# A change to a kernel

A Trainium2 kernel in raw Bass. Each change is traced through the code before it is run; then its result is given, and at the end why.

## The inputs

From the reference program:

~~~python
D_MODEL = 1024
BATCH = 1
SEQ = 512
DEPTH = 1
HEAD_DIM = 64
SB_HEADS = 8
SA_HEADS = 8
SA_KV_HEADS = 2
IDX_HEADS = 8
IDX_DIM = 32
TOPK_MAX = 256
Q_BLOCK = 128
D_FF = 4 * D_MODEL
EPS = 1e-6
SB_W = SB_HEADS * HEAD_DIM
SA_QW = SA_HEADS * HEAD_DIM
SA_KVW = SA_KV_HEADS * HEAD_DIM
IDX_QW = IDX_HEADS * IDX_DIM
SPLIT_SIZES = (SB_W, SB_W, SB_W, SA_QW, SA_KVW, SA_KVW, IDX_QW, IDX_DIM, IDX_HEADS, D_MODEL, D_MODEL)
PROJ_W = SB_W * 3 + SA_QW + 2 * SA_KVW + IDX_QW + IDX_DIM + IDX_HEADS + 2 * D_MODEL
kernel_name = "hybrid_stickbreak_dsa_gated_block"
_drawn_inputs = setup_inputs
def setup_inputs(seed: int = 0) -> dict:
    key = jax.random.key(seed)
    ks = jax.random.split(key, 16)
    L = DEPTH
    def nrm(k, shape, fan_in):
        return jax.random.normal(k, shape, jnp.float32) * (fan_in ** -0.5)
    def gain(k, shape):
        return 1.0 + 0.02 * jax.random.normal(k, shape, jnp.float32)
    return {
        "x": jax.random.normal(ks[0], (BATCH, SEQ, D_MODEL), jnp.float32),
        "norm_mix": gain(ks[1], (L, D_MODEL)),
        "w_in": nrm(ks[2], (L, D_MODEL, PROJ_W), D_MODEL),
        "q_norm_sb": gain(ks[3], (L, HEAD_DIM)),
        "k_norm_sb": gain(ks[4], (L, HEAD_DIM)),
        "q_norm_sa": gain(ks[5], (L, HEAD_DIM)),
        "k_norm_sa": gain(ks[6], (L, HEAD_DIM)),
        "w_branch_sb": nrm(ks[7], (L, SB_W, D_MODEL), SB_W),
        "w_branch_sa": nrm(ks[8], (L, SA_QW, D_MODEL), SA_QW),
        "w_out": nrm(ks[9], (L, D_MODEL, D_MODEL), D_MODEL),
        "norm_mlp": gain(ks[10], (L, D_MODEL)),
        "w_ff1": nrm(ks[11], (L, D_MODEL, D_FF), D_MODEL),
        "w_ff2": nrm(ks[12], (L, D_FF, D_MODEL), D_FF),
    }
def setup_inputs(seed=0):
    import zlib
    import numpy as np
    out = dict(_drawn_inputs(seed))
    spreads = {}
    factors = {'q_norm_sb': 8.0, 'k_norm_sb': 8.0, 'q_norm_sa': 8.0, 'k_norm_sa': 8.0, 'norm_mlp': 3.367}
    for name, (base, spread) in spreads.items():
        noise = np.random.default_rng([zlib.crc32(name.encode()), seed]).standard_normal(out[name].shape)
        drawn = base * np.exp(spread * noise) if base else spread * noise
        out[name] = __import__('jax').numpy.asarray(drawn.astype(out[name].dtype))
    for name, factor in factors.items():
        out[name] = (out[name] * factor).astype(out[name].dtype)
    return out
~~~

## The kernel

This version passes the check below. Parts that the changes do not touch are left out, as marked.

~~~python
from contextlib import ExitStack
import concourse.bass as bass
from concourse import mybir
ALU = mybir.AluOpType
ACT = mybir.ActivationFunctionType
AX = mybir.AxisListType
F32 = mybir.dt.float32
F32R = mybir.dt.float32r
I32 = mybir.dt.int32
BF16 = mybir.dt.bfloat16
P = 128
S = 512
D = 1024
FF = 4 * D
TB = S // P
KD = D // P
HD = 64
SBH = 8
SAH, SAKV = 8, 2
GQ = SAH // SAKV
IXH, IXD = 8, 32
TOPK = min(256, S // 4)
EPS = 1e-6
MASKED = -1e30
TAKEN = -3e38
C_QSB, C_KSB, C_VSB, C_QSA, C_KVI = 0, 512, 1024, 1536, 2048
C_KW = 2560
C_GATE = 2600
RAW, CUT, SLAB = 4, 2, 2048
GROUPS = [C_KVI, C_QSB, C_KSB, C_QSA, C_VSB]
KVI, QSB, KSB, QSA, VSB = range(5)
SL_PROJ = 0
SL_GATE = SL_PROJ + 2 * len(GROUPS)
SL_BR = SL_GATE + 8
SL_OUT = SL_BR + 4
SL_FF = SL_OUT + 4
FG = 4
SL_END = SL_FF + 8 * FG
ZCOL = [0, 512, 1024, 896]
ZW = 1280
WARM = (8, 27)
def block_kernel(nc, x, norm_mix, w_in, q_norm_sb, k_norm_sb, q_norm_sa, k_norm_sa,
                 w_branch_sb, w_branch_sa, w_out, norm_mlp, w_ff1, w_ff2, out):
    ctx = ExitStack()
    with ctx:
        def sb(name, shape, dt, where=ctx):
            return where.enter_context(nc.sbuf_tensor(name, shape, dt))
        def sem(name):
            return ctx.enter_context(nc.semaphore(name))
        raw = sb("raw", [P, RAW, SLAB], F32)
        cut_hi = sb("cut_hi", [P, CUT, SLAB], F32R)
        cut_lo = sb("cut_lo", [P, CUT, SLAB], F32R)
        a_hi = sb("a_hi", [P, KD, S], F32R)
        a_lo = sb("a_lo", [P, KD, S], F32R)
        gates = sb("gates", [P, 16, S], F32)
        qz_sb = sb("qz_sb", [P, SBH, S], F32)
        oT_sb = qz_sb[:, 0::2, :]
        qT_sa = sb("qT_sa", [P, 4, S], F32)
# ... lines 59 to 69 left out
        w_tok = sb("w_tok", [P, TB, IXH], F32)
# ... lines 71 to 86 left out
        lg = sb("lg", [P, 2, ZW], F32, early)
        sp_hi = sb("sp_hi", [P, ZW], F32R, early)
        sp_lo = sb("sp_lo", [P, ZW], F32R, early)
# ... lines 90 to 96 left out
        late.close()
        def slot(j, n=1):
            return gates[:, j:j + n, :].rearrange("p a b -> p (a b)")
        x_tok = gates[:, 0:8, :].rearrange("p (m a) b -> p m (a b)", m=TB)
        xres = x_tok
        SQ = 8
        def rows_t(u):
            return slot((10 if u < 8 else 12) + u % 2)
        xn2 = [slot(8, 2), slot(10, 2)]
        ff_sq, ff_relu = [slot(12), slot(13)], [slot(14), slot(15)]
        tok = [slot(0), slot(1)]
        qixT = [slot(3), slot(4)]
        kw_sb = slot(6)
        kz_ix = gates[:, 12:16, :]
        kw_raw = lg[:, 0, 0:320].rearrange("p (k c) -> p k c", k=KD)
        gain_rows = lg[0:20, 0, 384:512]
        kw_hi, kw_lo = (t[:, 0:320].rearrange("p (k c) -> p k c", k=KD) for t in (sp_hi, sp_lo))
        rel = [slot(7), slot(8)]
        MOFF = [0, 128, 384, 768]
        topmask = [topm[:, MOFF[b]:MOFF[b] + (b + 1) * P] for b in range(TB)]
        weights = [gates[:, a:a + 3, :].rearrange("p a b -> p (a b)")[:, 0:ZW] for a in (8, 11)]
        lg_flat = lg[:, :, :].rearrange("p a b -> p (a b)")
        sa_s = [lg_flat[:, j * S:(j + 1) * S] for j in range(4)]
        sa_bias = [qz_sb[:, 2 * j + 1, :] for j in range(4)]
        pT = [kv_sb[:, j].rearrange("p a b -> p (a b)").rearrange("p (g i r t) -> p g i r t", g=SAKV, i=4, r=2)
              for j in range(2)]
        ps = ctx.enter_context(nc.psum_tensor("ps", [P, 8 * S], F32))
        def bank(j, a=0, b=S):
            return ps[:, j * S + a:j * S + b]
# ... lines 126 to 135 left out
        nt_done, nt_gained, nt_hi, nt_cut = sem("nt_done"), sem("nt_gained"), sem("nt_hi"), sem("nt_cut")
        proj_done, sq_done, ss_done, hr_done = sem("proj_done"), sem("sq_done"), sem("ss_done"), sem("hr_done")
        proj_out, tr_done, tr_out = sem("proj_out"), sem("tr_done"), sem("tr_out")
        kix_done, kix_out, kix_rep, wT_done, w_ready = sem("kix_done"), sem("kix_out"), sem("kix_rep"), sem("wT_done"), sem("w_ready")
        rel_done, relu_done, score_done, causal_done, mask_ready, kix_zero, q_zero = sem("rel_done"), sem("relu_done"), sem("score_done"), sem("causal_done"), sem("mask_ready"), sem("kix_zero"), sem("q_zero")
        mask0 = sem("mask0")
        z_done, ln_done, sp_done, tri_done, a_done, av_done, osb_out = (sem(n) for n in (
            "z_done", "ln_done", "sp_done", "tri_done", "a_done", "av_done", "osb_out"))
# ... lines 144 to 153 left out
        def rows(w, r0, nk, c0, nc_):
            return w[r0:r0 + nk * P, c0:c0 + nc_].rearrange("(k p) c -> p k c", p=P)
# ... lines 156 to 178 left out
        def slab_arrived(i):
            n = sum(len(slab_source(j)) for j in range(i % RAW, i + 1, RAW))
            return raw_in[i % RAW], 16 * n
# ... lines 182 to 197 left out
        def cut_slot(i, part, k, nk):
            w = SLAB // nk
            slab = part[:, i % CUT, :]
            if i == SL_FF:
                slab = cut3_hi if part is cut_hi else cut3_lo
            return slab[:, k * w:(k + 1) * w]
        def act_cut(i, part=0, parts=1):
            if part == 0:
                nc.scalar.wait_ge(*slab_arrived(i))
                if i >= CUT and i != SL_FF:
                    nc.scalar.wait_ge(*slab_used(i - CUT))
            w = SLAB // parts
            cut = nc.scalar.activation(cut_slot(i, cut_hi, part, parts), raw[:, i % RAW, part * w:(part + 1) * w], ACT.Copy)
            if part == parts - 1:
                cut.then_inc(hi_done, 1)
        def dve_cut(i, part=0, parts=1):
            nc.vector.wait_ge(hi_done, i + 1)
            w = SLAB // parts
            cut = nc.vector.tensor_tensor(cut_slot(i, cut_lo, part, parts), raw[:, i % RAW, part * w:(part + 1) * w],
                                          cut_slot(i, cut_hi, part, parts).bitcast(F32), ALU.subtract)
            if part == parts - 1:
                cut.then_inc(lo_done, 1)
        def stationary_weights(i, k, nk, col, dst, rhs_hi, rhs_lo, start, stop):
            w_hi = cut_slot(i, cut_hi, k, nk)[:, col:col + P]
            w_lo = cut_slot(i, cut_lo, k, nk)[:, col:col + P]
            nc.tensor.matmul(dst, w_hi, rhs_hi, start=start, stop=False)
            nc.tensor.matmul(dst, w_hi, rhs_lo, start=False, stop=False)
            return nc.tensor.matmul(dst, w_lo, rhs_hi, start=False, stop=stop)
        def moving_weights(i, k, dst, l_hi, l_lo, start, stop):
            w_hi, w_lo = cut_slot(i, cut_hi, k, 4), cut_slot(i, cut_lo, k, 4)
            nc.tensor.matmul(dst, l_hi, w_hi, start=start, stop=False)
            nc.tensor.matmul(dst, l_hi, w_lo, start=False, stop=False)
            return nc.tensor.matmul(dst, l_lo, w_hi, start=False, stop=stop)
        def sa_head(n):
            r, g = divmod(n % 8, SAKV)
            return GQ * g + r
        block = ctx.enter_context(nc.Block())
        @block.sync
        def _(sp):
            def load(i):
                if i >= RAW:
                    sp.wait_ge(lo_done, i - RAW + 1)
                for p0, np_, nk, src in slab_source(i):
                    dst = raw[p0:p0 + np_, i % RAW, :].rearrange("p (k c) -> p k c", k=nk)
                    sp.dma_start(dst, src).then_inc(raw_in[i % RAW], 16)
            sp.dma_start(x_tok[:, 0, :], x_d[0:P, :]).then_inc(x_in[0], 16)
            sp.dma_start(gain_rows[0:8, :], norm_mix[0].rearrange("(a b) -> a b", b=P)).then_inc(gains_in, 16)
            sp.dma_start(gain_rows[8:16, :], norm_mlp[0].rearrange("(a b) -> a b", b=P)).then_inc(gains_in, 16)
            for j, g in enumerate((q_norm_sb, k_norm_sb, q_norm_sa, k_norm_sa)):
                sp.dma_start(gain_rows[16 + j:17 + j, :].rearrange("o (a b) -> o a b", b=HD),
                             g.unsqueeze(1).to_broadcast([1, 2, HD])).then_inc(gains_in, 16)
            load(0)
            sp.dma_start(x_tok[:, 1, :], x_d[P:2 * P, :]).then_inc(x_in[1], 16)
            load(1)
            for m in range(2, TB):
                sp.dma_start(x_tok[:, m, :], x_d[m * P:(m + 1) * P, :]).then_inc(x_in[m], 16)
            sp.dma_start(kw_raw, rows(win, 0, 8, C_KW, 40)).then_inc(kw_in, 16)
            for i in range(2, 6):
                load(i)
            sp.wait_ge(kix_zero, 1)
            sp.wait_ge(kix_out, 1)
            for q in range(4):
                sp.dma_start(kz_ix[32 * q:32 * q + 32, q, :], kw_sb[0:IXD, :]).then_inc(kix_rep, 16)
            for i in range(6, SL_OUT + 4):
                load(i)
            for m in range(TB):
                sp.wait_ge(mg_cut, 4 * (m // 2) + 4)
                sp.dma_start(xres[:, m, :], x_d[m * P:(m + 1) * P, :]).then_inc(x2_in[m], 16)
            for i in range(SL_OUT + 4, SL_END):
                load(i)
            for n in range(2):
                for m in range(TB):
                    sp.wait_ge(f2_out, 8 * (FG - 1) + 4 * n + m + 1)
                    sp.dma_start(out[0, m * P:(m + 1) * P, n * 512:(n + 1) * 512],
                                 xres[:, m, n * 512:(n + 1) * 512]).then_inc(y_out, 16)
            sp.wait_ge(y_out, 16 * 8)
        @block.gpsimd
        def _(pool):
            count = [0]
            def link(ins):
                count[0] += 1
                ins.then_inc(pool_self, 1)
                pool.wait_ge(pool_self, count[0])
# ... lines 281 to 291 left out
            def rows_rsqrt(m):
                pool.wait_ge(row_sq, m + 1)
                link(pool.tensor_scalar(row_ms[:, m:m + 1], row_ss[:, m:m + 1], 1.0 / D, EPS, ALU.mult, ALU.add))
                pool.tensor_tensor(row_r[:, m:m + 1], row_ms[:, m:m + 1], minus_half[:, 0:1],
                                   ALU.pow).then_inc(row_ready, 1)
# ... lines 297 to 299 left out
            for g in range(4):
                nh = 2 if g == KVI else 8
                for m in range(TB):
                    if g == KVI and m == 2:
                        pool.memset(kz_ix, 0.0).then_inc(kix_zero, 1)
                        pool.memset(kz_sa[:, :, :], 0.0).then_inc(q_zero, 1)
                    if g == QSB and m:
                        pool.wait_ge(score_done, 8 * m)
                        diag = topmask[m][:, m * P:(m + 1) * P]
                        pool.affine_select(out=diag, in_=diag, compare_op=ALU.is_ge, fill=MASKED, base=0,
                                           pattern=[[-1, P]], channel_multiplier=1).then_inc(causal_done, 1)
                    pool.wait_ge(ss_done, n_norm + 1)
                    j = n_norm % 2
# ... lines 313 to 316 left out
                if g == KVI:
                    pool.memset(qz_sb[:, :, :], 0.0).then_inc(q_zero, 1)
                if g == QSB:
                    link(pool.iota(dist_i, pattern=[[-1, S]], base=S - P, channel_multiplier=1))
# ... lines 321 to 325 left out
            for n in range(32):
# ... lines 327 to 330 left out
                if n % 8 == 0:
                    if b:
                        pool.wait_ge(mask_ready, b)
                    link(pool.tensor_scalar(bias, dist[:, (3 - b) * P:S], -0.5, None, ALU.mult))
                    pool.tensor_tensor(bias, bias, topmask[b], ALU.add).then_inc(bias_done, 1)
# ... lines 336 to 349 left out
        def _(act):
            A = nc.scalar.activation
            def norm_square(m, src, junk):
                A(junk, src, ACT.Square, accum_out=row_ss[:, m:m + 1]).then_inc(row_sq, 1)
            def norm_hi(u, dst):
                m, hf = divmod(u % 8, 2)
                act.wait_ge(nt_gained, u + 1)
                A(dst[:, 4 * hf:4 * hf + 4, m * P:(m + 1) * P],
                  rows_t(u).rearrange("p (a b) -> p a b", a=4), ACT.Copy).then_inc(nt_hi, 1)
# ... lines 359 to 377 left out
            for j in (16, 18):
                A(gain[:, j:j + 1], gain[:, j:j + 1], ACT.Copy, scale=HD ** -0.5).then_inc(gain_ready, 1)
            act.wait_ge(kw_in, 16)
            A(kw_hi, kw_raw, ACT.Copy).then_inc(kw_hi_done, 1)
            def square(n):
                g, m = divmod(n, TB)
                act.wait_ge(proj_done, n + 1)
                if n >= 1:
                    act.wait_ge(ss_done, n)
                w = P if g == KVI else S
                A(slot(2)[:, 0:w], bank(m, 0, w), ACT.Square).then_inc(sq_done, 1)
            def turned(n):
                g, m = divmod(n, TB)
                act.wait_ge(tr_done, n + 1)
                b, t = 4 + n % 2, slice(m * P, (m + 1) * P)
                if g == KVI:
                    for q in range(2):
                        p = slice(64 * q, 64 * q + 64)
                        A(kz_sa[p, q, t], bank(b, 0, P)[p, :], ACT.Copy, scale=gain[p, 19:20])
                    A(qixT[0][:, t], bank(b, P, 2 * P), ACT.Copy)
                    A(qixT[1][:, t], bank(b, 2 * P, 3 * P), ACT.Copy).then_inc(tr_out, 1)
                elif g == QSB:
                    for q in range(2):
                        p = slice(64 * q, 64 * q + 64)
                        ins = A(qz_sb[p, q::2, t], bank(b)[p, :].rearrange("p (a b) -> p a b", a=4), ACT.Copy,
                                scale=gain[p, 16:17])
                    ins.then_inc(tr_out, 1)
                else:
                    dst, gj = {KSB: (kT_sb, 17), QSA: (qT_sa, 18)}[g]
                    A(dst[:, :, t], bank(b).rearrange("p (a b) -> p a b", a=4), ACT.Copy,
                      scale=gain[:, gj:gj + 1]).then_inc(tr_out, 1)
            for g in range(5):
                if g == KVI:
                    for m in range(3):
                        square(m)
                else:
                    if g == QSB:
                        act.wait_ge(gain_ready, 3)
                        act.wait_ge(q_zero, 1)
                    if g == KSB:
                        act.wait_ge(q_zero, 2)
                    for m in range(TB):
                        turned(4 * (g - 1) + m)
                if g != QSB:
                    act_cut(2 * g + 2)
                if g == QSB:
                    act.wait_ge(wT_done, 1)
                    A(w_tok[:, :, :], bank(7, 0, TB * IXH).rearrange("p (a b) -> p a b", a=TB), ACT.Copy,
                      scale=IXH ** -0.5).then_inc(w_ready, 1)
                    for u in range(24):
                        w = (u // 8 + 2) * P
                        act.wait_ge(rel_done, u + 1)
                        if u >= 2:
                            act.wait_ge(score_done, u - 1)
                        A(rel[u % 2][:, 0:w], bank(6 + u % 2, 0, w), ACT.Relu, scale=IXD ** -0.5).then_inc(relu_done, 1)
                        if u == 1:
                            act_cut(2 * g + 2)
                        if u % 6 == 5 and u < 18:
                            square(4 * g + u // 6)
                if g < 4:
                    for m in range(3 if g in (KVI, QSB) else 0, TB):
                        square(4 * g + m)
                act_cut(2 * g + 3)
            def zset(h):
                return ps[:, 3 * (h % 2) * S:3 * (h % 2) * S + ZW]
            def log_part(h):
                act.wait_ge(z_done, h + 1)
                if h >= 2:
                    act.wait_ge(tri_done, h - 1)
                buf = lg[:, h % 2, :]
                A(buf, zset(h), ACT.Abs).then_inc(act_self, 1)
                act.wait_ge(act_self, 2 * h + 1)
                A(buf, buf, ACT.Exp, scale=-1.0).then_inc(act_self, 1)
                act.wait_ge(act_self, 2 * h + 2)
                A(buf, buf, ACT.Ln, bias=1.0).then_inc(ln_done, 1)
            def gate_out(f):
                act.wait_ge(gate_done, f + 1)
                A(gates[:, f, :], bank(7), ACT.Exp, scale=-1.0).then_inc(gate_exp, 1)
            glns = [0]
            def gate_sigmoid(f):
                act.wait_ge(gate_exp, f + 1)
                A(gates[:, f, :], gates[:, f, :], ACT.Ln, bias=1.0).then_inc(gate_ln, 1)
                glns[0] += 1
                act.wait_ge(gate_ln, glns[0])
                A(gates[:, f, :], gates[:, f, :], ACT.Exp, scale=-1.0).then_inc(gsb_ready if f < 8 else gsa_ready, 1)
            log_part(0)
            for h in range(SBH):
# ... lines 465 to 527 left out
            def ff1_hidden(c):
                act.wait_ge(f1_done, c + 1)
                A(ff_relu[c % 2], bank(6 + c % 2), ACT.Relu).then_inc(f1_relu, 1)
                act.wait_ge(f1_sq, c + 1)
                A(a_hi[:, c % KD, :], ff_sq[c % 2], ACT.Copy).then_inc(f1_hi, 1)
# ... lines 533 to 541 left out
        def _(dve):
            count = [0]
            def link(ins):
                count[0] += 1
                ins.then_inc(dve_self, 1)
                dve.wait_ge(dve_self, count[0])
            V = nc.vector
# ... lines 549 to 554 left out
            def norm_scale(m, dst, src):
                dve.wait_ge(row_ready, m + 1)
                V.tensor_scalar(dst, src, row_r[:, m:m + 1], None, ALU.mult).then_inc(row_scaled, 1)
            def norm_gain(u, g0):
                hf = u % 2
                dve.wait_ge(nt_done, u + 1)
                if u >= 2:
                    dve.wait_ge(nt_cut, u - 1)
                V.tensor_tensor(rows_t(u).rearrange("p (a b) -> p a b", a=4),
                                bank(4 + u % 2).rearrange("p (a b) -> p a b", a=4),
                                gain[:, g0 + 4 * hf:g0 + 4 * hf + 4].unsqueeze(2).to_broadcast([P, 4, P]),
                                ALU.mult).then_inc(nt_gained, 1)
            def norm_lo(u, hi, lo):
                m, hf = divmod(u % 8, 2)
                at = (slice(None), slice(4 * hf, 4 * hf + 4), slice(m * P, (m + 1) * P))
                dve.wait_ge(nt_hi, u + 1)
                V.tensor_tensor(lo[at], rows_t(u).rearrange("p (a b) -> p a b", a=4), hi[at].bitcast(F32),
                                ALU.subtract).then_inc(nt_cut, 1)
            def norm_block(m, g0, hi, lo):
                for u in (2 * m, 2 * m + 1):
                    norm_gain(u, g0)
                for u in (2 * m, 2 * m + 1):
                    norm_lo(u, hi, lo)
# ... lines 578 to 589 left out
            def topk_steps():
                for b in range(1, TB):
                    dve.wait_ge(causal_done, b)
                    for r in range(TOPK // 8):
                        link(V.max(best8[:, :], topmask[b]))
                        link(V.match_replace(out=topmask[b], in_to_replace=best8[:, :], in_values=topmask[b],
                                             imm_value=TAKEN))
                        yield
                    V.tensor_scalar(topmask[b], topmask[b], TAKEN * 0.5, MASKED, ALU.is_gt, ALU.mult).then_inc(mask_ready, 1)
                    yield
            steps = topk_steps()
            def topk(n):
                for _ in range(n):
                    next(steps, None)
            def head_sums(n):
                g, m = divmod(n, TB)
                nh = 2 if g == KVI else 8
                dve.wait_ge(sq_done, n + 1)
                if n >= 2:
                    dve.wait_ge(hr_done, n - 1)
                V.tensor_reduce(head_ss[:, n % 2, 0:nh], slot(2)[:, 0:nh * HD].rearrange("p (h d) -> p h d", d=HD),
                                AX.X, ALU.add).then_inc(ss_done, 1)
            def head_scaled(n):
                g, m = divmod(n, TB)
                nh = 2 if g == KVI else 8
                if n >= 2:
                    dve.wait_ge(tr_done, n - 1)
                dve.wait_ge(hr_done, n + 1)
                r = head_r[:, n % 2, 0:nh]
                if g == KVI:
                    V.tensor_copy(v_sa[:, m, :], bank(m, P, 2 * P))
                    V.tensor_copy(tok[n % 2][:, P:3 * P], bank(m, 2 * P, 4 * P))
                if g == QSA:
                    V.tensor_tensor(tok[n % 2].rearrange("p (r g d) -> p g r d", g=2, d=HD),
                                    bank(m).rearrange("p (g r d) -> p g r d", g=2, d=HD),
                                    r.rearrange("p (g r) -> p g r", g=2).unsqueeze(3).to_broadcast([P, 2, 4, HD]),
                                    ALU.mult).then_inc(proj_out, 1)
                else:
                    V.tensor_tensor(tok[n % 2][:, 0:nh * HD].rearrange("p (h d) -> p h d", d=HD),
                                    bank(m, 0, nh * HD).rearrange("p (h d) -> p h d", d=HD),
                                    r.unsqueeze(2).to_broadcast([P, nh, HD]), ALU.mult).then_inc(proj_out, 1)
            for g in range(5):
                if g == KVI:
                    head_sums(0)
                    head_scaled(0)
                    head_sums(1)
                    head_scaled(1)
                    head_sums(2)
                if g != QSB:
                    dve_cut(2 * g + 2)
                if g == QSB:
                    dve.wait_ge(w_ready, 1)
                    for u in range(24):
                        b, h = u // 8 + 1, u % 8
                        dve.wait_ge(relu_done, u + 1)
                        src, wgt = rel[u % 2][:, 0:(b + 1) * P], w_tok[:, b, h:h + 1]
                        if h == 0:
                            V.tensor_scalar(topmask[b], src, wgt, None, ALU.mult).then_inc(score_done, 1)
                        else:
                            dve.wait_ge(score_done, u)
                            V.scalar_tensor_tensor(out=topmask[b], in0=src, scalar=wgt, in1=topmask[b],
                                                   op0=ALU.mult, op1=ALU.add).then_inc(score_done, 1)
                        if u == 1:
                            dve_cut(2 * g + 2)
                        if u % 6 == 5 and u < 18:
                            head_sums(4 * g + u // 6)
                        if u in (9, 15):
                            head_scaled(4 * g + u // 6 - 1)
                if g < 4:
                    if g == KVI:
                        dve.wait_ge(kix_done, 1)
                        V.tensor_copy(kw_sb[0:40, :], bank(6)[0:40, :]).then_inc(kix_out, 1)
                    for m in range(2 if g in (KVI, QSB) else 0, TB):
                        if g > QSB or m == 3:
                            head_sums(4 * g + m)
                        if g >= KSB:
                            topk(1)
                        head_scaled(4 * g + m)
                else:
                    for m in range(TB):
                        dve.wait_ge(proj_done, 16 + m + 1)
                        V.tensor_copy(v_sb[:, m, :], bank(m)).then_inc(proj_out, 1)
                        topk(1)
# ... lines 673 to 675 left out
            def zset(h):
                return ps[:, 3 * (h % 2) * S:3 * (h % 2) * S + ZW]
            def softplus(h):
                buf = lg[:, h % 2, :]
                dve.wait_ge(ln_done, h + 1)
                link(V.scalar_tensor_tensor(out=buf, in0=zset(h), scalar=0.0, in1=buf, op0=ALU.max, op1=ALU.add))
                if h >= 1:
                    dve.wait_ge(tri_done, h)
                link(V.tensor_copy(sp_hi[:, :], buf))
                V.tensor_tensor(sp_lo[:, :], buf, sp_hi[:, :].bitcast(F32), ALU.subtract).then_inc(sp_done, 1)
            def sa_values_out(u):
                b, rp = divmod(u, 2)
                dve.wait_ge(pv_done, u + 1)
                V.tensor_copy(qT_sa[:, 2 * rp:2 * rp + 2, b * P:(b + 1) * P],
                              bank(4 + u % 2, 0, 2 * P).rearrange("p (a b) -> p a b", a=2)).then_inc(osa_out, 1)
            def sa_logits(n):
                w, j = (n // 8 + 1) * P, n % 4
                dve.wait_ge(s_done, n + 1)
                dve.wait_ge(bias_done, n + 1)
                dve.wait_ge(tri_done, 7 if n < 2 else 8)
                if n >= 4:
                    dve.wait_ge(pt_done, n - 3)
                V.tensor_tensor_reduce(out=sa_s[j][:, 0:w], in0=bank(n % 2, 0, w), in1=sa_bias[j][:, 0:w],
                                       scale=-1.0, scalar=3.0e38, op0=ALU.add, op1=ALU.min,
                                       accum_out=snmax[:, j:j + 1]).then_inc(smax_done, 1)
            def pair_out(c):
                dve.wait_ge(av_done, c + 1)
                V.tensor_copy(oT_sb[:, c, :], bank(6)).then_inc(osb_out, 1)
# ... lines 704 to 746 left out
            def add_to_x(n, m):
                part = xres[:, m, n * 512:(n + 1) * 512]
                return V.tensor_tensor(part, bank(m), part, ALU.add)
# ... lines 750 to 764 left out
            def ff1_square(c):
                dve.wait_ge(f1_relu, c + 1)
                if c >= 2:
                    dve.wait_ge(f1_cut, c - 1)
                V.scalar_tensor_tensor(out=ff_sq[c % 2], in0=bank(6 + c % 2), scalar=0.0, in1=ff_relu[c % 2],
                                       op0=ALU.max, op1=ALU.mult).then_inc(f1_sq, 1)
# ... lines 771 to 784 left out
        def _(pe):
            T = nc.tensor
            def norm_turn(m, src):
                pe.wait_ge(row_scaled, m + 1)
                for hf in range(2):
                    u = 2 * m + hf
                    if u >= 2:
                        pe.wait_ge(nt_gained, u - 1)
                    for k in range(4):
                        t = T.transpose(bank(4 + u % 2, k * P, (k + 1) * P),
                                        src[:, (4 * hf + k) * P:(4 * hf + k + 1) * P], ident[:, :])
                    t.then_inc(nt_done, 1)
            def keep_warm(n):
                for _ in range(n):
                    T.matmul(bank(6), ident_b, cold_b[:, :], start=True, stop=True)
# ... lines 800 to 803 left out
            T.transpose(bank(7, 0, 20), gain_rows[:, :], ident[0:20, 0:20]).then_inc(gain_t, 1)
            def slab_ready(i):
                pe.wait_ge(lo_done, i + 1)
            def project_part(g, half, m, between=None):
                for k in range(4):
                    kk, t = 4 * half + k, slice(m * P, (m + 1) * P)
                    mm = moving_weights(SL_PROJ + 2 * g + half, k, bank(m), a_hi[:, kk, t], a_lo[:, kk, t],
                                        start=(kk == 0), stop=(kk == 7))
                    if between is not None and k < 3:
                        between(2 * k)
                        between(2 * k + 1)
                return mm
            def project(g, half):
                slab_ready(SL_PROJ + 2 * g + half)
                for m in range(TB):
                    if half == 0:
                        pe.wait_ge(proj_out, 4 * (g - 1) + m + 1)
                    mm = project_part(g, half, m)
                    if half == 1:
                        mm.then_inc(proj_done, 1)
                    elif m == TB - 1:
                        mm.then_inc(half_done, 1)
                    if half == 0:
                        turn(4 * (g - 1) + m)
            def turn(n):
                g, m = divmod(n, TB)
                pe.wait_ge(proj_out, n + 1)
                if n >= 2:
                    pe.wait_ge(tr_out, n - 1)
                for k in range(3 if g == KVI else 4):
                    t = T.transpose(bank(4 + n % 2, k * P, (k + 1) * P), tok[n % 2][:, k * P:(k + 1) * P], ident[:, :])
                t.then_inc(tr_done, 1)
# ... lines 836 to 838 left out
            for m in range(TB):
# ... lines 840 to 845 left out
                if m == 1:
                    norm_turn(2, x_tok[:, 2, :])
                project_part(KVI, 1, m).then_inc(proj_done, 1)
                if m == 1:
                    norm_turn(3, x_tok[:, 3, :])
            pe.wait_ge(kw_cut, 1)
            for k in range(KD):
                T.matmul(bank(6)[0:40, :], kw_hi[:, k, :], a_hi[:, k, :], start=(k == 0), stop=False)
                T.matmul(bank(6)[0:40, :], kw_hi[:, k, :], a_lo[:, k, :], start=False, stop=False)
                mm = T.matmul(bank(6)[0:40, :], kw_lo[:, k, :], a_hi[:, k, :], start=False, stop=(k == KD - 1))
            mm.then_inc(kix_done, 1)
            def index_weights():
                pe.wait_ge(kix_out, 1)
                for m in range(TB):
                    t = T.transpose(bank(7, m * IXH, (m + 1) * IXH), kw_sb[32:40, m * P:(m + 1) * P], ident[32:40, 32:40])
                t.then_inc(wT_done, 1)
                pe.wait_ge(tr_out, 4)
                pe.wait_ge(kix_rep, 64)
                pe.wait_ge(w_ready, 1)
            def index_logits(u):
                b, h = u // 8 + 1, u % 8
                if u >= 2:
                    pe.wait_ge(relu_done, u - 1)
                T.matmul(bank(6 + u % 2, 0, (b + 1) * P), qixT[h // 4][:, b * P:(b + 1) * P],
                         kz_ix[:, h % 4, 0:(b + 1) * P], start=True, stop=True).then_inc(rel_done, 1)
            for g in range(1, 5):
                project(g, 0)
                if g == QSB:
                    index_weights()
                    slab_ready(3)
                    for m in range(TB):
                        project_part(g, 1, m, lambda o: index_logits(6 * m + o)).then_inc(proj_done, 1)
                else:
                    project(g, 1)
            def zt(h, i, t0=None):
                t0 = i if t0 is None else t0
                a = 3 * (h % 2) * S + ZCOL[i]
                return ps[:, a + (t0 - i) * P:a + (4 - i) * P]
            def logits(h):
                c = h // 2
                if h >= 2:
                    pe.wait_ge(a_done, h - 1)
                for i in range(4):
                    T.matmul(zt(h, i), kT_sb[:, c, i * P:(i + 1) * P], qz_sb[:, h, i * P:S],
                             start=(i != 3), stop=False, skip_group_check=True)
                    mm = T.matmul(zt(h, i)[:, 0:P], ident_b, mask_b, start=False, stop=False, skip_group_check=True)
                mm.then_inc(z_done, 1)
            def sum_later(h):
                pe.wait_ge(sp_done, h + 1)
                for i in range(4):
                    for j in range(i, 4):
# ... lines 897 to 901 left out
                        for part in (sp_hi, sp_lo):
                            mm = T.matmul(zt(h, i, j), tri_r if i == j else ones_r, part[:, a:a + (4 - j) * P],
                                          start=False, stop=False, skip_group_check=True)
                mm.then_inc(tri_done, 1)
            def weighted_values(c):
                pe.wait_ge(a_done, 2 * c + 2)
                if c >= 1:
                    pe.wait_ge(osb_out, c)
                for i in range(4):
                    for h in (2 * c, 2 * c + 1):
                        p0 = 64 * (h % 2)
                        mm = T.matmul(bank(6, i * P, S)[p0:p0 + 64, :], v_sb[:, i, h * HD:(h + 1) * HD],
                                      weights[h % 2][:, ZCOL[i]:ZCOL[i] + (4 - i) * P], start=(i == 0), stop=(i == 3),
                                      skip_group_check=True)
                mm.then_inc(av_done, 1)
            def gate(f, k0=0, k1=KD):
                i = SL_GATE + f // 2
                if k0 == 0:
                    slab_ready(i)
                    if f >= 1:
                        pe.wait_ge(gate_exp, f)
                for k in range(k0, k1):
                    mm = stationary_weights(i, k, KD, (f % 2) * P, bank(7), a_hi[:, k, :], a_lo[:, k, :],
                                            start=(k == 0), stop=(k == KD - 1))
                if k1 == KD:
                    mm.then_inc(gate_done, 1)
            def sa_scores(n):
                b = n // 8
                r, g = divmod(n % 8, SAKV)
                if n >= 2:
                    pe.wait_ge(smax_done, n - 1)
                T.matmul(bank(n % 2, 0, (b + 1) * P), qT_sa[:, r, b * P:(b + 1) * P],
                         kz_sa[:, g, 0:(b + 1) * P], start=True, stop=True).then_inc(s_done, 1)
# ... lines 935 to 953 left out
            def sa_turn(n):
                b = n // 8
                pe.wait_ge(pn_done, n + 1)
                if n >= 2:
                    pe.wait_ge(pt_out, n - 1)
                for i in range(b + 1):
                    t = T.transpose(bank(2 + n % 2, i * P, (i + 1) * P), sa_s[n % 4][:, i * P:(i + 1) * P], ident[:, :])
                t.then_inc(pt_done, 1)
            def sa_values(u):
                b = u // 2
                pe.wait_ge(pt_out, 4 * u + 4)
                if u >= 2:
                    pe.wait_ge(osa_out, u - 1)
                for i in range(b + 1):
                    for g in range(SAKV):
                        mm = T.matmul(bank(4 + u % 2, 0, 2 * P)[64 * g:64 * g + 64, :], v_sa[:, i, 64 * g:64 * g + 64],
                                      pT[u % 2][:, g, i], start=(i == 0), stop=(i == b))
                mm.then_inc(pv_done, 1)
# ... lines 972 to 1000 left out
            def out_part(n, half, m):
                for k in range(4):
                    kk, t = 4 * half + k, slice(m * P, (m + 1) * P)
                    if n == 0 and m == 0:
                        pe.wait_ge(mg_cut, kk + 1)
                    mm = moving_weights(SL_OUT + 2 * n + half, k, bank(m), a_hi[:, kk, t], a_lo[:, kk, t],
                                        start=(kk == 0), stop=(kk == 7))
                return mm
# ... lines 1009 to 1027 left out
            def ff1_part(c, t0, t1):
                for k in range(KD):
                    mm = stationary_weights(SL_FF + 8 * (c // 8) + c % 8 // 2, k, KD, (c % 2) * P,
                                            bank(6 + c % 2, t0, t1), b_hi[:, k, t0:t1], b_lo[:, k, t0:t1],
                                            start=(k == 0), stop=(k == KD - 1))
                return mm
# ... lines 1034 to 1069 left out
_INS = ["x", "norm_mix", "w_in", "q_norm_sb", "k_norm_sb", "q_norm_sa", "k_norm_sa",
        "w_branch_sb", "w_branch_sa", "w_out", "norm_mlp", "w_ff1", "w_ff2"]
_OUTS = [((1, S, D), "float32")]
def kernel(**inputs):
# ... lines 1074 to 1079 left out
    for name in _INS:
        a = _np.ascontiguousarray(inputs[name])
        arrays[f"in_{name}_dram"] = a
        args.append(nc.dram_tensor(f"in_{name}_dram", a.shape, _mybir.dt.from_np(a.dtype), kind="ExternalInput").ap())
    for i, (shape, dtype) in enumerate(_OUTS):
        dt = _mybir.dt.from_np(_np.dtype(dtype))
        args.append(nc.dram_tensor(f"out_{i}_dram", shape, dt, kind="ExternalOutput").ap())
# ... lines 1087 to 1091 left out
~~~

## The check

Each version is built for the chip and then run in the instruction-level simulator with its race detector on. The run must end, and the outputs must be finite and agree with the reference within bounds. A version can fail by a data race, a semaphore race, a deadlock, NaN or inf, wrong values, a read of memory that it has not written, or a refusal by the build. The simulator fills memory that was never written with NaN and refuses most reads of bytes that still belong to an earlier tile. The race detector takes semaphore waits and drains, with what follows from them, as order. Queue order serves between TensorE's matmuls and transposes, except in the row-tile case below; on another engine it does not order a compute instruction's write after an earlier compute instruction's read, whatever the distance. It also counts as data races, when nothing orders them, two engines on one PSUM bank and 32-partition quadrant, reads included; two matmuls from different row tiles of one tiling mode into one bank and quadrant; and two Pool instructions in which different Q7 cores both read or both write the same 16 partitions, the cores being counted from each operand's start partition. A wait on an engine's compute instruction covers its earlier compute instructions. Most reads of SBUF or PSUM bytes last written under another tensor's name are refused, padding included.

## Change 1, to the kernel above

~~~diff
--- before.py
+++ after.py
@@ -52,6 +52,12 @@
         cut_lo = sb("cut_lo", [P, CUT, SLAB], F32R)
         a_hi = sb("a_hi", [P, KD, S], F32R)
         a_lo = sb("a_lo", [P, KD, S], F32R)
+        stacks = ExitStack()
+        sb("below_k_stack", [P, 5, S], F32, stacks)
+        k_stack = sb("k_stack", [P, S], F32R, stacks)
+        sb("below_q_stack", [P, 2, S], F32, stacks)
+        q_stack = sb("q_stack", [P, IXH, S], F32R, stacks)
+        stacks.close()
         gates = sb("gates", [P, 16, S], F32)
         qz_sb = sb("qz_sb", [P, SBH, S], F32)
         oT_sb = qz_sb[:, 0::2, :]
@@ -105,17 +111,18 @@
         xn2 = [slot(8, 2), slot(10, 2)]
         ff_sq, ff_relu = [slot(12), slot(13)], [slot(14), slot(15)]
         tok = [slot(0), slot(1)]
-        qixT = [slot(3), slot(4)]
         kw_sb = slot(6)
-        kz_ix = gates[:, 12:16, :]
+        lg_flat = lg[:, :, :].rearrange("p a b -> p (a b)")
+        q_parts = [t[:, 0:2 * S].rearrange("p (a b) -> p a b", a=2) for t in (sp_hi, sp_lo)]
+        k_parts = [slot(3).bitcast(F32R), slot(4).bitcast(F32R)]
+        q_in, k_in = gates[:, 8:16, :], slot(5)
         kw_raw = lg[:, 0, 0:320].rearrange("p (k c) -> p k c", k=KD)
         gain_rows = lg[0:20, 0, 384:512]
         kw_hi, kw_lo = (t[:, 0:320].rearrange("p (k c) -> p k c", k=KD) for t in (sp_hi, sp_lo))
-        rel = [slot(7), slot(8)]
+        rel = [lg_flat[:, j * S:(j + 1) * S] for j in range(2)]
         MOFF = [0, 128, 384, 768]
         topmask = [topm[:, MOFF[b]:MOFF[b] + (b + 1) * P] for b in range(TB)]
         weights = [gates[:, a:a + 3, :].rearrange("p a b -> p (a b)")[:, 0:ZW] for a in (8, 11)]
-        lg_flat = lg[:, :, :].rearrange("p a b -> p (a b)")
         sa_s = [lg_flat[:, j * S:(j + 1) * S] for j in range(4)]
         sa_bias = [qz_sb[:, 2 * j + 1, :] for j in range(4)]
         pT = [kv_sb[:, j].rearrange("p a b -> p (a b)").rearrange("p (g i r t) -> p g i r t", g=SAKV, i=4, r=2)
@@ -136,8 +143,8 @@
         nt_done, nt_gained, nt_hi, nt_cut = sem("nt_done"), sem("nt_gained"), sem("nt_hi"), sem("nt_cut")
         proj_done, sq_done, ss_done, hr_done = sem("proj_done"), sem("sq_done"), sem("ss_done"), sem("hr_done")
         proj_out, tr_done, tr_out = sem("proj_out"), sem("tr_done"), sem("tr_out")
-        kix_done, kix_out, kix_rep, wT_done, w_ready = sem("kix_done"), sem("kix_out"), sem("kix_rep"), sem("wT_done"), sem("w_ready")
-        rel_done, relu_done, score_done, causal_done, mask_ready, kix_zero, q_zero = sem("rel_done"), sem("relu_done"), sem("score_done"), sem("causal_done"), sem("mask_ready"), sem("kix_zero"), sem("q_zero")
+        kix_done, kix_out, ix_stacked, wT_done, w_ready = sem("kix_done"), sem("kix_out"), sem("ix_stacked"), sem("wT_done"), sem("w_ready")
+        rel_done, relu_done, score_done, causal_done, mask_ready, q_zero, qix_hi, ix_ready = sem("rel_done"), sem("relu_done"), sem("score_done"), sem("causal_done"), sem("mask_ready"), sem("q_zero"), sem("qix_hi"), sem("ix_ready")
         mask0 = sem("mask0")
         z_done, ln_done, sp_done, tri_done, a_done, av_done, osb_out = (sem(n) for n in (
             "z_done", "ln_done", "sp_done", "tri_done", "a_done", "av_done", "osb_out"))
@@ -254,10 +261,16 @@
             sp.dma_start(kw_raw, rows(win, 0, 8, C_KW, 40)).then_inc(kw_in, 16)
             for i in range(2, 6):
                 load(i)
-            sp.wait_ge(kix_zero, 1)
             sp.wait_ge(kix_out, 1)
-            for q in range(4):
-                sp.dma_start(kz_ix[32 * q:32 * q + 32, q, :], kw_sb[0:IXD, :]).then_inc(kix_rep, 16)
+            for quad in range(4):
+                p = slice(IXD * quad, IXD * quad + IXD)
+                sp.dma_start(k_in[p, :], k_parts[quad % 2][0:IXD, :].bitcast(F32)).then_inc(ix_stacked, 16)
+            sp.wait_ge(tr_out, 4)
+            for quad in range(4):
+                p = slice(IXD * quad, IXD * quad + IXD)
+                for h in range(4):
+                    sp.dma_start(q_in[p, h::4, :],
+                                 q_parts[quad // 2][IXD * h:IXD * h + IXD, :, :].bitcast(F32)).then_inc(ix_stacked, 16)
             for i in range(6, SL_OUT + 4):
                 load(i)
             for m in range(TB):
@@ -301,11 +314,11 @@
                 nh = 2 if g == KVI else 8
                 for m in range(TB):
                     if g == KVI and m == 2:
-                        pool.memset(kz_ix, 0.0).then_inc(kix_zero, 1)
                         pool.memset(kz_sa[:, :, :], 0.0).then_inc(q_zero, 1)
-                    if g == QSB and m:
-                        pool.wait_ge(score_done, 8 * m)
-                        diag = topmask[m][:, m * P:(m + 1) * P]
+                    if g == KSB and m != 2:
+                        b = (1, 2, None, 3)[m]
+                        pool.wait_ge(score_done, 8 * b)
+                        diag = topmask[b][:, b * P:(b + 1) * P]
                         pool.affine_select(out=diag, in_=diag, compare_op=ALU.is_ge, fill=MASKED, base=0,
                                            pattern=[[-1, P]], channel_multiplier=1).then_inc(causal_done, 1)
                     pool.wait_ge(ss_done, n_norm + 1)
@@ -394,8 +407,8 @@
                     for q in range(2):
                         p = slice(64 * q, 64 * q + 64)
                         A(kz_sa[p, q, t], bank(b, 0, P)[p, :], ACT.Copy, scale=gain[p, 19:20])
-                    A(qixT[0][:, t], bank(b, P, 2 * P), ACT.Copy)
-                    A(qixT[1][:, t], bank(b, 2 * P, 3 * P), ACT.Copy).then_inc(tr_out, 1)
+                    A(q_parts[0][:, :, t], bank(b, P, 3 * P).rearrange("p (a b) -> p a b", a=2),
+                      ACT.Copy).then_inc(qix_hi, 1)
                 elif g == QSB:
                     for q in range(2):
                         p = slice(64 * q, 64 * q + 64)
@@ -406,6 +419,19 @@
                     dst, gj = {KSB: (kT_sb, 17), QSA: (qT_sa, 18)}[g]
                     A(dst[:, :, t], bank(b).rearrange("p (a b) -> p a b", a=4), ACT.Copy,
                       scale=gain[:, gj:gj + 1]).then_inc(tr_out, 1)
+            def index_start():
+                act.wait_ge(wT_done, 1)
+                A(w_tok[:, :, :], bank(7, 0, TB * IXH).rearrange("p (a b) -> p a b", a=TB), ACT.Copy,
+                  scale=IXH ** -0.5).then_inc(w_ready, 1)
+                act.wait_ge(ix_stacked, 20 * 16)
+                A(q_stack[:, 0:4, :], q_in[:, 0:4, :], ACT.Copy).then_inc(ix_ready, 1)
+            def index_relus(part):
+                for u in range(4 * part, 4 * part + 4):
+                    w = (u // 8 + 2) * P
+                    act.wait_ge(rel_done, u + 1)
+                    if u >= 2:
+                        act.wait_ge(score_done, u - 1)
+                    A(rel[u % 2][:, 0:w], bank(6 + u % 2, 0, w), ACT.Relu, scale=IXD ** -0.5).then_inc(relu_done, 1)
             for g in range(5):
                 if g == KVI:
                     for m in range(3):
@@ -417,25 +443,16 @@
                     if g == KSB:
                         act.wait_ge(q_zero, 2)
                     for m in range(TB):
+                        if g == KSB and m == 2:
+                            index_start()
+                        if g == KSB and m >= 2:
+                            index_relus(m - 2)
                         turned(4 * (g - 1) + m)
-                if g != QSB:
-                    act_cut(2 * g + 2)
-                if g == QSB:
-                    act.wait_ge(wT_done, 1)
-                    A(w_tok[:, :, :], bank(7, 0, TB * IXH).rearrange("p (a b) -> p a b", a=TB), ACT.Copy,
-                      scale=IXH ** -0.5).then_inc(w_ready, 1)
-                    for u in range(24):
-                        w = (u // 8 + 2) * P
-                        act.wait_ge(rel_done, u + 1)
-                        if u >= 2:
-                            act.wait_ge(score_done, u - 1)
-                        A(rel[u % 2][:, 0:w], bank(6 + u % 2, 0, w), ACT.Relu, scale=IXD ** -0.5).then_inc(relu_done, 1)
-                        if u == 1:
-                            act_cut(2 * g + 2)
-                        if u % 6 == 5 and u < 18:
-                            square(4 * g + u // 6)
+                act_cut(2 * g + 2)
                 if g < 4:
-                    for m in range(3 if g in (KVI, QSB) else 0, TB):
+                    for m in range(3 if g == KVI else 0, TB):
+                        if g == KSB:
+                            index_relus(2 + m)
                         square(4 * g + m)
                 act_cut(2 * g + 3)
             def zset(h):
@@ -628,6 +645,17 @@
                     V.tensor_tensor(tok[n % 2][:, 0:nh * HD].rearrange("p (h d) -> p h d", d=HD),
                                     bank(m, 0, nh * HD).rearrange("p (h d) -> p h d", d=HD),
                                     r.unsqueeze(2).to_broadcast([P, nh, HD]), ALU.mult).then_inc(proj_out, 1)
+            def index_scores(part):
+                for u in range(4 * part, 4 * part + 4):
+                    b, h = u // 8 + 1, u % 8
+                    dve.wait_ge(relu_done, u + 1)
+                    src, wgt = rel[u % 2][:, 0:(b + 1) * P], w_tok[:, b, h:h + 1]
+                    if h == 0:
+                        V.tensor_scalar(topmask[b], src, wgt, None, ALU.mult).then_inc(score_done, 1)
+                    else:
+                        dve.wait_ge(score_done, u)
+                        V.scalar_tensor_tensor(out=topmask[b], in0=src, scalar=wgt, in1=topmask[b],
+                                               op0=ALU.mult, op1=ALU.add).then_inc(score_done, 1)
             for g in range(5):
                 if g == KVI:
                     head_sums(0)
@@ -635,32 +663,36 @@
                     head_sums(1)
                     head_scaled(1)
                     head_sums(2)
-                if g != QSB:
-                    dve_cut(2 * g + 2)
                 if g == QSB:
+                    for m in range(TB):
+                        dve.wait_ge(qix_hi, m + 1)
+                        t = slice(m * P, (m + 1) * P)
+                        V.tensor_tensor(q_parts[1][:, :, t], bank(4 + m % 2, P, 3 * P).rearrange("p (a b) -> p a b", a=2),
+                                        q_parts[0][:, :, t].bitcast(F32), ALU.subtract).then_inc(tr_out, 1)
+                if g == KSB:
+                    dve.wait_ge(ix_stacked, 20 * 16)
+                    V.tensor_copy(k_stack[:, :], k_in)
+                    V.tensor_copy(q_stack[:, 4:8, :], q_in[:, 4:8, :]).then_inc(ix_ready, 1)
                     dve.wait_ge(w_ready, 1)
-                    for u in range(24):
-                        b, h = u // 8 + 1, u % 8
-                        dve.wait_ge(relu_done, u + 1)
-                        src, wgt = rel[u % 2][:, 0:(b + 1) * P], w_tok[:, b, h:h + 1]
-                        if h == 0:
-                            V.tensor_scalar(topmask[b], src, wgt, None, ALU.mult).then_inc(score_done, 1)
-                        else:
-                            dve.wait_ge(score_done, u)
-                            V.scalar_tensor_tensor(out=topmask[b], in0=src, scalar=wgt, in1=topmask[b],
-                                                   op0=ALU.mult, op1=ALU.add).then_inc(score_done, 1)
-                        if u == 1:
-                            dve_cut(2 * g + 2)
-                        if u % 6 == 5 and u < 18:
-                            head_sums(4 * g + u // 6)
-                        if u in (9, 15):
-                            head_scaled(4 * g + u // 6 - 1)
+                    index_scores(0)
+                    index_scores(1)
+                dve_cut(2 * g + 2)
                 if g < 4:
                     if g == KVI:
                         dve.wait_ge(kix_done, 1)
-                        V.tensor_copy(kw_sb[0:40, :], bank(6)[0:40, :]).then_inc(kix_out, 1)
-                    for m in range(2 if g in (KVI, QSB) else 0, TB):
-                        if g > QSB or m == 3:
+                        link(V.tensor_copy(k_parts[0][0:IXD, :], bank(6)[0:IXD, :]))
+                        V.tensor_tensor(k_parts[1][0:IXD, :], bank(6)[0:IXD, :], k_parts[0][0:IXD, :].bitcast(F32),
+                                        ALU.subtract)
+                        V.tensor_copy(kw_sb[32:40, :], bank(6)[32:40, :]).then_inc(kix_out, 1)
+                    if g == KSB:
+                        for m in range(TB):
+                            index_scores(2 + m)
+                            if m < 3:
+                                head_sums(4 * g + m)
+                            if m in (1, 2):
+                                head_scaled(4 * g + m - 1)
+                    for m in range(2 if g in (KVI, KSB) else 0, TB):
+                        if g in (QSB, QSA) or m == 3:
                             head_sums(4 * g + m)
                         if g >= KSB:
                             topk(1)
@@ -809,16 +841,19 @@
                     kk, t = 4 * half + k, slice(m * P, (m + 1) * P)
                     mm = moving_weights(SL_PROJ + 2 * g + half, k, bank(m), a_hi[:, kk, t], a_lo[:, kk, t],
                                         start=(kk == 0), stop=(kk == 7))
-                    if between is not None and k < 3:
-                        between(2 * k)
-                        between(2 * k + 1)
+                    if between is not None:
+                        between(k)
                 return mm
-            def project(g, half):
+            def project(g, half, index=False):
                 slab_ready(SL_PROJ + 2 * g + half)
                 for m in range(TB):
                     if half == 0:
                         pe.wait_ge(proj_out, 4 * (g - 1) + m + 1)
-                    mm = project_part(g, half, m)
+                    u0 = 4 * (4 * half + m - 2)
+                    if index and u0 == 0:
+                        pe.wait_ge(ix_ready, 2)
+                        pe.wait_ge(w_ready, 1)
+                    mm = project_part(g, half, m, (lambda k: index_logits(u0 + k)) if index and u0 >= 0 else None)
                     if half == 1:
                         mm.then_inc(proj_done, 1)
                     elif m == TB - 1:
@@ -859,24 +894,17 @@
                 for m in range(TB):
                     t = T.transpose(bank(7, m * IXH, (m + 1) * IXH), kw_sb[32:40, m * P:(m + 1) * P], ident[32:40, 32:40])
                 t.then_inc(wT_done, 1)
-                pe.wait_ge(tr_out, 4)
-                pe.wait_ge(kix_rep, 64)
-                pe.wait_ge(w_ready, 1)
             def index_logits(u):
                 b, h = u // 8 + 1, u % 8
                 if u >= 2:
                     pe.wait_ge(relu_done, u - 1)
-                T.matmul(bank(6 + u % 2, 0, (b + 1) * P), qixT[h // 4][:, b * P:(b + 1) * P],
-                         kz_ix[:, h % 4, 0:(b + 1) * P], start=True, stop=True).then_inc(rel_done, 1)
+                T.matmul(bank(6 + u % 2, 0, (b + 1) * P), q_stack[:, h, b * P:(b + 1) * P],
+                         k_stack[:, 0:(b + 1) * P], start=True, stop=True).then_inc(rel_done, 1)
             for g in range(1, 5):
-                project(g, 0)
-                if g == QSB:
+                if g == KSB:
                     index_weights()
-                    slab_ready(3)
-                    for m in range(TB):
-                        project_part(g, 1, m, lambda o: index_logits(6 * m + o)).then_inc(proj_done, 1)
-                else:
-                    project(g, 1)
+                project(g, 0, g == KSB)
+                project(g, 1, g == KSB)
             def zt(h, i, t0=None):
                 t0 = i if t0 is None else t0
                 a = 3 * (h % 2) * S + ZCOL[i]
~~~

### Trace

1. Hunks in order.
- Names: `below_k_stack` (5 slots), `k_stack` (1), `below_q_stack` (2) and `q_stack` (8) are opened after `a_lo` and closed before `gates`.
- Views: `qixT` and `kz_ix` go. `q_parts` sits in `sp_hi`/`sp_lo`, `k_parts` in slots 3 and 4, `k_in` in slot 5, `q_in` in slots 8-15, `rel` in `lg`.
- Semaphores: `kix_rep` and `kix_zero` go; `ix_stacked`, `qix_hi`, `ix_ready` come.
- SP: 4 + 16 stacking DMAs behind `kix_out` 1 and `tr_out` 4.
- Pool: the `kz_ix` memset goes; causal selects move to KSB at m = 0, 1, 3.
- ACT: KVI turn writes `q_parts[0]`; `index_start`, `index_relus`.
- DVE: low parts raise `tr_out`; `index_scores`; new k split; two fewer `topk(1)` in KSB.
- PE: index logits move to KSB and read `q_stack` and `k_stack`.

2. Addresses. Each slot is S*4 = 2048 bytes. 5 + 1 + 2 + 8 = 16 slots, the size of `gates`. So `k_stack` is exactly slot 5 and `q_stack` exactly slots 8-15. No space is added.

3. Names at reads. DMAs write `k_in` and `q_in` as `gates`; the copies read that name and write the stack names at identical bytes. PE reads only stack names. Later printed users of slots 5 and 8-15 such as `weights`, `gate_out`, `xres` and `xn2` are destinations first.

4. Stacking content. `k_in` quadrants 0-3 hold hi, lo, hi, lo (`quad % 2`). `q_in` quadrants hold hi, hi, lo, lo (`quad // 2`). A 128-row product gives all four hi/lo terms. `q_in[p, h::4, :]` takes heads h and h+4 from partitions 32h.., a = 0, 1, shape [32, 2, 512] both sides; this matches the old `qixT[h // 4]` with quadrant `h % 4`. Every partition, head and column is written. Precision is that of a hi/lo split, with lo*lo kept.

5. Is `ix_stacked` counted right? 4 + 4*4 = 20 DMAs, 320; both waits ask for `20 * 16`, the full total, so no partial count can pass.

6. k split. After `kix_done`, `link` orders `k_parts[0]` before the subtract reads it. Each DVE instruction has one PSUM tensor. `kw_sb[32:40, :]` carries `kix_out`, covering both parts. Slots 3-6 held `x_tok`, last read by PE `norm_turn` before the `kix_done` matmuls. PE also passed `kw_cut`, so `kw_raw` in `lg` is finished before `rel` is written.

7. Are `q_parts` clear of `kw_hi` and `kw_lo`? ACT writes them after `tr_done` 1, a PE transpose later than the matmuls that read them. DVE follows `qix_hi`. `softplus` rewrites these bytes on DVE, which waited for `ix_stacked` 320.

8. Banks 4 and 5 in the KVI turn. ACT reads bank 4 at m = 0 and raises `qix_hi` to 1; DVE then reads it and raises `tr_out` to 1; turn(2) writes bank 4 after `tr_out` n-1 = 1. The two readers never overlap, and at m = 1 ACT is on bank 5 while DVE is on bank 4.

9. `tr_out` now has two raisers. Can ACT's first increment stand in for DVE's fourth? ACT's turned(4) needs `tr_done` 5; turn(4) needs `proj_out` 5, raised by head_scaled(4), which follows all four DVE subtracts on DVE. A wait on an engine's compute instruction covers its earlier compute instructions, so the increments are ordered and SP's wait on 4 is sound.

10. Start-up hang? Turn(2) needs DVE to reach QSB. DVE first runs head_scaled(3) with `tr_done` 2, which turns 0 and 1 give, since they need only `proj_out` 1 and 2. PE m = 3 then needs `proj_out` 4, present, and `tr_out` reaches 4. SP blocks there with slabs up to 5 loaded; slabs 2 and 3 are enough for QSB, 4 and 5 for KSB. Load(6) follows. No cycle.

11. KSB first half. PE m = 0 and 1 run turn(4) and turn(5). DVE's head_scaled(7) needs `tr_done` 6, turn(5), before PE stops at `ix_ready` 2. Cut 5 needs `proj_done` 8 at most. DVE then copies, ACT does `index_start` after turned(5), and `ix_ready` becomes 2. u0 = 4*(0+2-2) = 0. Logits 2 waits `relu_done` 1; relu 2 waits `score_done` 1 from `index_scores(0)`. Turn(6) needs `tr_out` 5, given by turned(4). Part 1 follows turned(6). It moves.

12. KSB second half. u0 runs 8, 12, 16, 20; ACT parts 2-5 and DVE parts 2-5 match, 24 in all. DVE: part 2, sums(8), part 3, sums(9), scaled(8). Pool at m = 1 wants `score_done` 16, already given by part 3, so `hr_done` 10 comes before scaled(9). Scaled(10) wants `tr_done` 9, from PE turn(8), which needs `proj_out` 9: scaled(8) gave it. Scaled(11) wants `hr_done` 12; Pool m = 3 wants `score_done` 24, done. Slab 6 is cut before part 2, after `turned(7)`. No cycle.

13. `head_r` ring: sums(10) follows scaled(8), and sums(11) follows scaled(9), so Pool rewrites no half in use even with its own lines 313-316 left out.

14. Removed waits: `tr_out` 4 and `kix_rep` 64 on PE. `ix_ready` 2 follows `ix_stacked` 320, whose DMAs followed `tr_out` 4. `w_ready` remains before logits 1 writes bank 7, so the K=8 transposes at row 32 and ACT's read are finished.

15. DMA into slots 8-15: earlier `rows_t` and norm junk users are on ACT and DVE, and SP's `tr_out` 4 covers both through `qix_hi`.

16. `rel` in `lg` against `log_part(0)`: ACT waits `z_done`, PE having waited `proj_out` values later than the last score on DVE. That orders it. Bank 7's first `gate` write is likewise behind relu 23 through `score_done` and `proj_out` 12.

17. Top-k takes 3*17 = 51 steps. Printed calls fall from 12 to 10; later calls are in left-out lines, and `next(steps, None)` tolerates excess. If those calls were exact, `mask_ready` 3 would be missing and Pool would hang. Undecidable here. Where `dist_i` lies is also left out.

18. Legality: the stack operands are written as F32R, shapes agree, and slices start at multiples of 32. Nothing refused is seen.

19. Weighing: no printed fault. The riskiest new access is the in-place rounding of DMA-written slots under new names, closed by `ix_stacked` 320 and then `ix_ready` 2. The remaining doubt is the left-out top-k call count. The forecast is a pass.

Verdict before the run: it passes the check (chance of passing: 83 in 100).

### Result

The version passed the check.

## Why change 1 passed

A near version deadlocked:

~~~text
DeadlockException: Deadlock detected!
simulate(): machine quiescent with 12 timeline(s) still parked — deadlock:
  Core 0: DVE waits for PE, PE waits for DVE.
  Core 0: DVE is stuck at I-1550 (EventSemaphore, just before kernel.py:642): tr_done (Sem140) is 4 and must be >= 5. PE I-3017 (Matmult, kernel.py:862) would add 1, but comes 21 instructions after I-2994, where PE is stuck; 11 more instructions would add to it.
  Core 0: PE is stuck at I-2994 (EventSemaphore, just before kernel.py:235): ix_ready (Sem154) is 1 and must be >= 2. DVE I-1562 (TensorCopy, kernel.py:672) would add 1, but comes 8 instructions after I-1550, where DVE is stuck.
[cut]
~~~

From that version to this one (the hunks that bear on the fault; 5 others are left out):

~~~diff
--- before.py
+++ after.py
@@ -437,12 +443,9 @@
                     if g == KSB:
                         act.wait_ge(q_zero, 2)
-                        act.wait_ge(wT_done, 1)
-                        A(w_tok[:, :, :], bank(7, 0, TB * IXH).rearrange("p (a b) -> p a b", a=TB), ACT.Copy,
-                          scale=IXH ** -0.5).then_inc(w_ready, 1)
-                        act.wait_ge(ix_stacked, 20 * 16)
-                        A(q_stack[:, 0:4, :], q_in[:, 0:4, :], ACT.Copy).then_inc(ix_ready, 1)
                     for m in range(TB):
-                        if g == KSB:
-                            index_relus(m)
+                        if g == KSB and m == 2:
+                            index_start()
+                        if g == KSB and m >= 2:
+                            index_relus(m - 2)
                         turned(4 * (g - 1) + m)
                 act_cut(2 * g + 2)
@@ -839,13 +842,17 @@
                     mm = moving_weights(SL_PROJ + 2 * g + half, k, bank(m), a_hi[:, kk, t], a_lo[:, kk, t],
                                         start=(kk == 0), stop=(kk == 7))
-                    if between is not None and k < 3:
+                    if between is not None:
                         between(k)
                 return mm
-            def project(g, half, between=None):
+            def project(g, half, index=False):
                 slab_ready(SL_PROJ + 2 * g + half)
                 for m in range(TB):
                     if half == 0:
                         pe.wait_ge(proj_out, 4 * (g - 1) + m + 1)
-                    mm = project_part(g, half, m, between and (lambda k: between(12 * half + 3 * m + k)))
+                    u0 = 4 * (4 * half + m - 2)
+                    if index and u0 == 0:
+                        pe.wait_ge(ix_ready, 2)
+                        pe.wait_ge(w_ready, 1)
+                    mm = project_part(g, half, m, (lambda k: index_logits(u0 + k)) if index and u0 >= 0 else None)
                     if half == 1:
                         mm.then_inc(proj_done, 1)
@@ -888,7 +895,4 @@
                     t = T.transpose(bank(7, m * IXH, (m + 1) * IXH), kw_sb[32:40, m * P:(m + 1) * P], ident[32:40, 32:40])
                 t.then_inc(wT_done, 1)
-                pe.wait_ge(tr_out, 4)
-                pe.wait_ge(ix_ready, 2)
-                pe.wait_ge(w_ready, 1)
             def index_logits(u):
                 b, h = u // 8 + 1, u % 8
@@ -900,6 +904,6 @@
                 if g == KSB:
                     index_weights()
-                project(g, 0, index_logits if g == KSB else None)
-                project(g, 1, index_logits if g == KSB else None)
+                project(g, 0, g == KSB)
+                project(g, 1, g == KSB)
             def zt(h, i, t0=None):
                 t0 = i if t0 is None else t0
~~~

The easiest break is the loop between PE and DVE around `ix_ready`. DVE raises its half of `ix_ready` only after all four QSB `head_scaled` calls. Those wait `tr_done` n - 1: 5 for n = 6 and 6 for n = 7. PE's turn(4) and turn(5) supply these counts inside `project(2, 0)`.

In the near version `index_weights()` held `pe.wait_ge(ix_ready, 2)` among its last three waits, before `project` for KSB. PE therefore stopped with only turns 0 to 3 issued. The message shows exactly this: DVE stuck with `tr_done` 4 where 5 is needed, and PE stuck with `ix_ready` 1 where 2 is needed. Each one's missing increment lies behind the other's wait.

Here the wait stands under `if index and u0 == 0`, and u0 = 4 * (0 + 2 - 2) = 0 first at half 0, m = 2. Turns 4 and 5 are then issued, so `tr_done` reaches 6 and head_scaled(7) can run. ACT is shifted to match: `index_start()` and `index_relus(0)` come at m = 2, after turned(4) and turned(5), so `tr_out` 5 is there for turn(6).

The rule comes from the code and the message: a wait must not precede, on its own engine's queue, an instruction that the awaited increment depends on.

On a chip. No chip run of this version is shown, and a pass in the simulator leaves that open.

The trace in hindsight. The forecast was right. Step 11 decided it: "DVE's head_scaled(7) needs `tr_done` 6, turn(5), before PE stops at `ix_ready` 2".
False detail in step 14: "`ix_stacked` 320, whose DMAs followed `tr_out` 4". Only the 16 q DMAs follow that wait; the 4 k DMAs stand before it, behind `kix_out`. The closure holds, since 320 counts all 20.
Steps 3 (first write of `weights`), 6 (`kw_cut`), 11 (`slab_used` behind cut 5) and 15 (norm junk) leaned on left-out lines. Step 17's counts recompute: 3 * 17 = 51 steps, printed calls 12 to 10. The pass settles its doubt about a missing `mask_ready` 3 for the simulator, and likewise where `dist_i` lies.

To carry over. When work is moved between loop phases and a wait moves with it, list what the engine raising that semaphore must itself wait for first, and check that the waiting engine has issued those instructions before it stops.
